# A change to a kernel

A Trainium2 kernel in Tile. Each change is traced through the code before it is run; then its result is given, and at the end why.

## The inputs

From the reference program:

~~~python
D_MODEL = 1024
BATCH = 1
SEQ = 1024
DEPTH = 1
CHUNK = 64
HEAD_DIM = 64
N_HEADS_A = 8
N_HEADS_B = 8
D_A = N_HEADS_A * HEAD_DIM
D_B = N_HEADS_B * HEAD_DIM
D_MIX = D_A + D_B
N_LEFT_CHUNKS = 8
BAND_CHUNKS = N_LEFT_CHUNKS + 1
REL_CLIP = 128
Q_BLOCK = 128
D_FF = 2816
CONV_WIDTH = 3
LN_EPS = 1e-5
DEEPNORM_ALPHA = (2.0 * DEPTH) ** 0.25
DEEPNORM_BETA = (8.0 * DEPTH) ** -0.25
PROJ_COLS = 3 * D_A + N_HEADS_A + 3 * D_B
SPLITS = (D_A, 2 * D_A, 3 * D_A, 3 * D_A + N_HEADS_A,
          3 * D_A + N_HEADS_A + D_B, 3 * D_A + N_HEADS_A + 2 * D_B)
GRID_W = 64
CTX_LEN = 256
N_MIXERS = 3
EPS = 1e-6
D_FF_2 = 4 * D_MODEL
N_DIRS = 2
GLA_HEADS = 4
GLA_DK = D_MODEL // 2
GLA_DV = D_MODEL
GLA_HK = GLA_DK // GLA_HEADS
GLA_HV = GLA_DV // GLA_HEADS
GLA_IN = 2 * GLA_DK + 2 * GLA_DV
GLA_GATE_RANK = 16
GLA_TAU = 16.0
GLA_CHUNK = 64
MLSTM_HEADS = 4
MLSTM_INNER = 2 * D_MODEL
MLSTM_HD = MLSTM_INNER // MLSTM_HEADS
MLSTM_QKV_BLOCK = 4
MLSTM_CONV = 4
MLSTM_CHUNK = 64
def setup_inputs(seed=0):
    out = dict(first_inputs(seed))
    for name, value in second_inputs(seed + 1).items():
        if name != "x":
            out[name + "_2"] = value
    return out
def setup_inputs(seed=0):
    import zlib
    import numpy as np
    out = dict(_drawn_inputs(seed))
    spreads = {}
    factors = {'rel_bias': 5.62,
     'conv_b': 5.966,
     'ctx_2': 3.249,
     'c_ctx_2': 5.108,
     'ada_b_2': 3.26,
     'norm1_g_2': 7.005,
     'norm2_g_2': 19.476,
     'gla_b_a_2': 5.903,
     'gla_g_head_2': 8.0,
     'final_g_2': 7.728}
    for name, (base, spread) in spreads.items():
        noise = np.random.default_rng([zlib.crc32(name.encode()), seed]).standard_normal(out[name].shape)
        drawn = base * np.exp(spread * noise) if base else spread * noise
        out[name] = jnp.asarray(drawn.astype(out[name].dtype))
    for name, factor in factors.items():
        out[name] = (out[name] * factor).astype(out[name].dtype)
    return out
~~~

## The kernel

This version passes the check below. Parts that the changes do not touch are left out, as marked.

~~~python
# ... lines 1 to 5 stand in the diff
from concourse import mybir
from concourse.masks import make_identity
F32 = mybir.dt.float32
F32R = mybir.dt.float32r
BF16 = mybir.dt.bfloat16
AF = mybir.ActivationFunctionType
ALU = mybir.AluOpType
PSUM = bass.MemoryType.PSUM
P = 128
D = 1024
T = 1024
NT = T // P
KD = D // P
# ... lines 19 to 22 left out
DFF = 2816
NCH = DFF // P
NMLP = 4096 // P
# ... lines 26 to 28 left out
CTXL = 256
HV = 256
QSC = 128.0 ** -0.5
TAU = 16.0
def drain(gen):
    for _ in gen:
        pass
def merge(gens):
    live = [[g, float(total), 0.0] for g, total in gens]
    while live:
        s = min(live, key=lambda e: e[2] / e[1])
        try:
            s[2] += next(s[0]) or 1.0
        except StopIteration:
            live.remove(s)
def build(tc, I, out, dbg=None, stop=None):
    nc = tc.nc
    PE, ACT, DVE, POOL, SP = nc.tensor, nc.scalar, nc.vector, nc.gpsimd, nc.sync
    ctx = ExitStack()
    def pool(stack, name, bufs, **kw):
        return stack.enter_context(tc.tile_pool(name=name, bufs=bufs, **kw))
    const = pool(ctx, "const", 1)
    actp = pool(ctx, "act", 1)
    rawp = pool(ctx, "wraw", 4)
    wp = pool(ctx, "wsplit", 4)
    banks = {}
    def set_banks(st, n, plan):
        banks.clear()
# ... lines 57 to 72 stand in the diff
            DVE.tensor_tensor(out=l, in0=raw, in1=h, op=ALU.subtract)
        else:
            ACT.activation(h, raw, AF.Identity, scale=scale)
            DVE.scalar_tensor_tensor(out=l, in0=raw, scalar=scale, in1=h, op0=ALU.mult, op1=ALU.subtract)
    def wlist(name):
        a = I[name]
        n = int(np.prod(a.shape[:-2]))
        if len(a.shape) == 4:
            a = a.rearrange("a b p n -> (a b) p n")
        return [a[i] for i in range(n)]
    def w_get(ap, n=P):
        m = ap.shape[-1] // 2
        out = []
        for i in range(2):
            r = rawp.tile([P, m], F32, tag="raw", name="raw")
            SP.dma_start(out=r, in_=ap[:, i * m:i * m + m])
            h = wp.tile([P, m], F32R, tag="wh", name="wh")
            l = wp.tile([P, m], F32R, tag="wl", name="wl")
            split(r, h, l)
            out += [(h[:, c:c + n], l[:, c:c + n]) for c in range(0, m, n)]
        return out
    def mm3(o, ah, al, bh, bl, first, last):
        PE.matmul(out=o, lhsT=ah, rhs=bh, start=first, stop=False)
        PE.matmul(out=o, lhsT=ah, rhs=bl, start=False, stop=False)
        PE.matmul(out=o, lhsT=al, rhs=bh, start=False, stop=last)
# ... lines 98 to 101 left out
    cs = const.tile([P, 16], F32, name="cs")
    convc = const.tile([P, 2 * NCH, 4], F32, name="convc")
    m2d = tc.dram_tile([P, D], F32, name="m2d")
    m5d = tc.dram_tile([P, D], F32, name="m5d")
    def ada(v, c0, n, ar, ac):
        accs = [ac.tile([P, n], F32, tag="acc", name="ada_acc")]
        if v < 2:
            accs.append(ac.tile([P, n], F32, tag="acc2", name="ada_acc2"))
# ... lines 110 to 117 left out
                    x = ac.tile([P, n], F32, tag="prod", name="ada_prod", bufs=2)
# ... lines 119 to 143 left out
    def attention_phase():
        st = ExitStack()
# ... lines 146 to 189 left out
        zt = f1.tile([P, NT * 8], F32, name="zt")
# ... lines 191 to 210 left out
            r = rawp.tile([P, 512], F32, tag="raw", name="raw")
# ... lines 212 to 216 left out
        for k in range(KD):
            r = pp.tile([P, T], F32, tag="P", name="xraw")
# ... lines 219 to 230 left out
            kc = slice(k % 4 * P, k % 4 * P + P)
            for half in range(2):
                c = slice(half * 512, half * 512 + 512)
                mm3(pq[half], qh[:, kc], ql[:, kc], hi[:, k, c], lo[:, k, c], k == 0, k == KD - 1)
                mm3(pk[half], kh[:, kc], kl[:, kc], hi[:, k, c], lo[:, k, c], k == 0, k == KD - 1)
        identb = f1.tile([P, P], BF16, name="identb")
        maskb = f1.tile([P, P], BF16, name="maskb")
        for t, n in ((cs, "cs"), (convc, "conv"), (ng, "norms"), (adab, "ada_b_p"), (ghead, "ghead")):
            SP.dma_start(out=t, in_=I[n])
        make_identity(nc, ident)
        DVE.tensor_copy(out=identb, in_=ident)
        POOL.memset(maskb, 0.0)
        POOL.affine_select(out=maskb, in_=maskb, pattern=[[-1, P]], compare_op=ALU.is_ge, fill=BIG, base=0, channel_multiplier=1)
        POOL.memset(ones, 1.0)
        sel8 = f1.tile([64, 8], F32R, name="sel8")
        selt = f1.tile([64, 8], F32, name="selt")
        DVE.tensor_copy(out=selt, in_=ident[0:64, 0:8])
        DVE.tensor_copy(out=selt[32:64], in_=ident[32:64, 32:40])
        DVE.tensor_copy(out=sel8, in_=selt)
        bf = f1.tile([8, 1], F32, name="bf")
        SP.dma_start(out=bf, in_=I["b_forget"])
# ... lines 252 to 254 left out
        cums = f1.tile([64, T], F32R, name="cums")
        def forget_sums():
            fa = pp.tile([P, T], F32, tag="P", name="fa")[0:8]
            fb = pp.tile([P, T], F32, tag="P", name="fb")[0:8]
            POOL.memset(cums.bitcast(F32), 0.0)
            for half in range(2):
                c = slice(half * 512, half * 512 + 512)
# ... lines 262 to 268 stand in the diff
            ACT.activation(fa, fa, AF.Exp, scale=-1.0)
            ACT.activation(fa, fa, AF.Ln, bias=1.0)
            DVE.tensor_tensor(out=fb, in0=fb, in1=fa, op=ALU.subtract)
            DVE.tensor_tensor_scan(out=fa, data0=ones[0:8].to_broadcast([8, T]), data1=fb, initial=0.0, op0=ALU.mult, op1=ALU.add)
            ACT.copy(cums[0:8], fa)
            DVE.tensor_tensor(out=cums[32:40], in0=fa, in1=cums[0:8], op=ALU.subtract)
        bias = {}
        def make_bias(h):
            bt = bp.tile([P, T], F32, tag="bias", name="bias")
            if h >= 8:
                for half in range(2):
                    c = slice(half * 512, half * 512 + 512)
                    psum = acc("S")
                    PE.matmul(out=psum, lhsT=sel8[:, h - 8:h - 7].to_broadcast([64, P]), rhs=cums[:, c], start=True, stop=True)
                    ACT.copy(bt[:, c], psum)
            else:
                SP.dma_start(out=bt[:, 0:640], in_=I["relb"][h])
                POOL.tensor_scalar(out=bt[:, 0:640], in0=bt[:, 0:640], scalar1=-1.0, scalar2=0.0, op0=ALU.mult, op1=ALU.add)
                POOL.memset(bt[0:64, 576:640], BIG)
                POOL.memset(bt[64:128, 0:64], BIG)
            bias[h] = bt
        Pt = {}
        yacc = {}
        def keys(h, t):
            return 0 if h >= 8 else max(0, t - 4)
        def stage_qk(h, j, i):
# ... lines 295 to 297 left out
            rows = slice(0, 64) if h % 2 == 0 else slice(64, 128)
# ... lines 299 to 301 left out
            Pm = pp.tile([P, T], F32, tag="P", name="P")
# ... lines 303 to 305 left out
            for n, (c0, c1) in enumerate(zip(cuts, cuts[1:])):
                S = acc("S", c1 - c0)
                kc = slice(k0 * P + c0, k0 * P + c1)
                PE.matmul(out=S, lhsT=X[:, tq], rhs=Y[:, kc], start=True, stop=False)
                diag = h >= 8 and c1 == W
                PE.matmul(out=S, lhsT=X[rows, tq], rhs=Dk[rows, kc], start=False, stop=not diag)
                if diag:
                    PE.matmul(out=S[:, c1 - c0 - P:c1 - c0], lhsT=identb, rhs=maskb, start=False, stop=True)
                DVE.tensor_tensor_reduce(out=Pm[:, c0:c1], in0=S, in1=bias[h][:, b0 + c0:b0 + c1], scale=1.0,
                                         scalar=BIG if n == 0 else mx[:, 3:4], op0=ALU.add, op1=ALU.min,
                                         accum_out=mx[:, 0:1] if c1 == W else mx[:, 3:4])
            ACT.activation(Pm[:, 0:W], Pm[:, 0:W], AF.Exp, bias=mx[:, 0:1], scale=-1.0, accum_out=mx[:, 1:2])
            DVE.reciprocal(out=mx[:, 2:3], in_=mx[:, 1:2])
            POOL.tensor_scalar(out=Pm[:, 0:W], in0=Pm[:, 0:W], scalar1=mx[:, 2:3], scalar2=0.0, op0=ALU.mult, op1=ALU.add)
            Pt[h, t] = Pm
        def items(h, j):
# ... lines 322 to 327 left out
            for kb, qs in [(kb, (0, 1)) for kb in full] + [(kb, (i,)) for kb, i in part]:
                n = P * len(qs)
                if used + n > 512:
                    grans.append((cur, used))
                    cur, used = [], 0
                cur.append((kb, qs, used))
                used += n
            grans.append((cur, used))
            return grans
        def stage_t(h, j, gran):
            cur, used = gran
            tp = acc("ptp")
            for kb, qs, off in cur:
# ... lines 341 to 347 stand in the diff
            DVE.tensor_tensor(out=pl[:, 0:used], in0=tp[:, 0:used], in1=ph[:, 0:used], op=ALU.subtract)
# ... lines 349 to 355 stand in the diff
                lhsT = V[kb][:, h % 4].rearrange("p a d -> p (a d)")
                w = P * len(qs)
                o = yps[:, qs[0] * P:qs[0] * P + w]
                for m, part in enumerate(pt):
                    PE.matmul(out=o, lhsT=lhsT, rhs=part[:, off:off + w], start=(first and n == 0 and m == 0),
                              stop=(last and n == len(cur) - 1 and m == 1))
        def stage_y(h, j):
            yps = yacc.pop((h, j))
            p, r, c = h // 2, (h % 2) * 64, slice(j * 256, j * 256 + 256)
            rows = slice(r, r + 64)
            tmp = sm.tile([64, 256], F32, tag="ytmp", name="ytmp", bufs=2)
            ACT.copy(tmp, yps[64:128])
            y = sm.tile([P, 256], F32, tag="ysum", name="ysum", bufs=2)
            DVE.tensor_tensor(out=y[rows], in0=yps[0:64], in1=tmp, op=ALU.add)
            if p < 7 or stop == "attn":
                SP.dma_start(out=ydram[p][rows, c], in_=y[rows])
            else:
                kk = (p + 4) % 8
                split(y[rows], hi[rows, kk, c], lo[rows, kk, c])
        vdone = [0]
        feed = [iter(())]
        def need_v(n):
            while vdone[0] < n:
                next(feed[0])
        pend = deque()
        pvdone = [0]
        def pv_next():
            cur, g, pt, first, last = pend.popleft()
            need_v(8 * (cur[0] // 4) + 2 * cur[1] + 2)
            stage_pv(*cur, g, pt, first, last)
            if last:
# ... lines 387 to 400 left out
        def attn():
            for n, cur in enumerate(units):
                yield from ahead(2 * n + AHEAD + 1)
                grans = items(*cur)
                for gi, g in enumerate(grans):
                    pt = stage_t(*cur, g)
                    pend.append((cur, g, pt, gi == 0, gi == len(grans) - 1))
                    if gi == 0:
                        yield from ahead(2 * n + AHEAD + 2)
# ... lines 410 to 424 left out
        def projections(p):
            if p % 2 == 0:
                while pvdone[0] < 8 * p:
                    yield 300
                for c in v_proj(p // 2):
                    vdone[0] += 1
                    yield c
                if p == 0:
                    forget_sums()
# ... lines 434 to 440 stand in the diff
        mod = modulation()
        def some(gen, n):
            for _ in range(n):
                try:
                    yield next(gen)
                except StopIteration:
                    return
        def split_y(p):
            kk = (p + 4) % 8
# ... lines 450 to 456 stand in the diff
                    while pvdone[0] < 8 * i + 8:
                        yield 1
                    split_y(i)
                    yield 1
        for p in range(8):
            feed[0] = projections(p)
            merge([(some(mod, 13), 13), (until_pair(), attn_cost(p)), (feed[0], 20801 * ((p % 2 == 0) + (p < 7)) + 1), (split_ys(p), 6)])
        return st
    st = attention_phase()
    if stop == "attn":
        for p in range(8):
            for c in (slice(0, 512), slice(512, T)):
                r = rawp.tile([P, 512], F32, tag="raw", name="raw")
                SP.dma_start(out=r, in_=ydram[p][:, c])
                SP.dma_start(out=dbg["y"][(p + 4) % 8][:, c], in_=r)
# ... lines 472 to 475 left out
    resp = pool(ctx, "res", 1)
    res = [resp.tile([P, D], F32, name=f"res{t}") for t in range(NT)]
    small = pool(ctx, "small", 4)
    x2d = [tc.dram_tile([P, D], F32, name=f"x2d{t}") for t in range(NT)]
    hd = [tc.dram_tile([P, D], F32, name=f"hd{t}") for t in range(NT)]
    s0d = tc.dram_tile([8, P, HV], F32, name="s0d")
    def toks(t):
        return slice(t * P, t * P + P)
    def rstd_of(v, eps, scale=1.0):
        t = small.tile([P, 2], F32, tag="rstd", name="rstd")
        DVE.tensor_scalar(out=t[:, 0:1], in0=v, scalar1=scale, scalar2=eps, op0=ALU.mult, op1=ALU.add)
        POOL.tensor_tensor(out=t[:, 1:2], in0=t[:, 0:1], in1=mhalf, op=ALU.pow)
# ... lines 488 to 500 stand in the diff
        ss = small.tile([P, 1], F32, tag="ss", name="ss")
        ACT.activation(junk, r, AF.Square, accum_out=ss)
        return rstd_of(ss, eps, 1.0 / n)
    def transposed(src, t, hi_t=None, lo_t=None, full=None, scale=None, shift=None, use="xtp"):
        hi_t = hi if hi_t is None else hi_t
        lo_t = lo if lo_t is None else lo_t
        for b in range(2):
# ... lines 508 to 514 stand in the diff
                    k = 4 * b + j
                    ACT.activation(full[:, k, :], tp[:, j * P:j * P + P], AF.Identity, bias=shift[:, k:k + 1], scale=scale[:, k:k + 1])
                o = full[:, 4 * b:4 * b + 4, :]
            h = hi_t[:, 4 * b:4 * b + 4, toks(t)]
            if full is None:
                ACT.copy(h, o)
            else:
                POOL.tensor_scalar(out=h, in0=o, scalar1=1.0, scalar2=0.0, op0=ALU.mult, op1=ALU.add)
            DVE.tensor_tensor(out=lo_t[:, 4 * b:4 * b + 4, toks(t)], in0=o, in1=h, op=ALU.subtract)
    def bcast(dst, name, row=0):
        a = I[name]
        SP.dma_start(out=dst, in_=a[row:row + 1, :].to_broadcast([P, D]))
    def square_product(wname, wo, done, scale=None, ks=range(KD)):
        W = I[wname]
        for half in range(2):
            ws = []
            for k in ks:
                r = wo.tile([P, 512], F32, tag="raw", name="woraw", bufs=2)
                SP.dma_start(out=r, in_=W[k, half])
                h = wo.tile([P, 512], F32R, tag="h", name="woh")
                l = wo.tile([P, 512], F32R, tag="l", name="wol")
                split(r, h, l, None if scale is None else scale[:, k:k + 1])
                ws.append((h, l))
            for t in range(NT):
                psum = acc("sq")
                for i, k in enumerate(ks):
                    mm3(psum, hi[:, k, toks(t)], lo[:, k, toks(t)], *ws[i], i == 0, i == KD - 1)
# ... lines 542 to 547 left out
    def gate_weights():
# ... lines 549 to 551 left out
        SP.dma_start(out=ba, in_=I["b_a"])
        for d in range(2):
            r = rawp.tile([96, 512], F32, tag="raw", name="a2raw")
            for i in range(3):
                SP.dma_start(out=r[32 * i:32 * i + 32], in_=I["a2"][:, d, :])
            ACT.copy(a2s[:, d, :], r)
            DVE.tensor_tensor(out=a2s[32:64, d, :], in0=r[32:64], in1=a2s[32:64, d, :], op=ALU.subtract)
    def low_rank(hs, ht, c0, n):
# ... lines 560 to 566 stand in the diff
    def gates(hs, h, c0, n, e, with_q):
        m = n // P
        ts = slice(c0 // P, c0 // P + m)
        t12, eq, ek = [], [], []
        for d in range(2):
            b = ba[:, 4 * d + h:4 * d + h + 1]
            z = acc("z", n)
            PE.matmul(out=z, lhsT=a2s[:, d, h * P:h * P + P], rhs=hs[:, c0:c0 + n], start=True, stop=True)
# ... lines 575 to 578 left out
            DVE.tensor_scalar(out=t2, in0=z, scalar1=b, scalar2=0.0, op0=ALU.add, op1=ALU.min)
            t12.append((t1, t2))
        for t1, t2 in t12:
            ACT.activation(t1, t1, AF.Ln, bias=1.0)
        for d, (t1, t2) in enumerate(t12):
            DVE.tensor_tensor(out=t2, in0=t2, in1=t1, op=ALU.subtract)
            for t in range(m):
                DVE.tensor_tensor_scan(out=t1[:, toks(t)], data0=ones.to_broadcast([P, P]), data1=t2[:, toks(t)], initial=0.0, op0=ALU.mult, op1=ALU.add)
            t3 = t1.rearrange("p (t s) -> p t s", s=P)
            DVE.tensor_copy(out=e[d][:, 2, ts], in_=t3[:, :, 63])
            DVE.tensor_tensor(out=e[d][:, 3, ts], in0=t3[:, :, 127], in1=e[d][:, 2, ts], op=ALU.subtract)
            ACT.activation(e[d][:, 0:2, ts], e[d][:, 2:4, ts], AF.Exp, scale=1.0 / TAU)
            DVE.tensor_tensor(out=t3, in0=t3, in1=e[d][:, 2, ts].unsqueeze(2).to_broadcast([P, m, P]), op=ALU.subtract)
            if d == 1:
                DVE.tensor_tensor(out=t1, in0=t2, in1=t1, op=ALU.subtract)
            if with_q:
                q = ge.tile([P, n], F32, tag="q", name="eq")
                ACT.activation(q, t1, AF.Exp, scale=1.0 / TAU)
                eq.append(q)
            k = ge.tile([P, n], F32, tag="k", name="ek")
            ACT.activation(k, t1, AF.Exp, scale=-1.0 / TAU)
            ek.append(k)
        return eq, ek
    def tile_factors(e, nt):
        for d in range(2):
            if d == 0:
                DVE.tensor_tensor(out=e[d][:, 2, 0:nt - 1], in0=e[d][:, 0, 1:nt], in1=e[d][:, 1, 0:nt - 1], op=ALU.mult)
            else:
                DVE.tensor_tensor(out=e[d][:, 2, 1:nt], in0=e[d][:, 0, 1:nt], in1=e[d][:, 1, 0:nt - 1], op=ALU.mult)
    def decays():
        return [gs.tile([P, 4, NT], F32, tag=f"e{d}", name="e") for d in range(2)]
    def feature_product(w, ah, al, N):
        w = w_get(w)
        for c0 in range(0, N, 512):
            c = slice(c0, min(N, c0 + 512))
            psum = acc("fp", c.stop - c0)
            for k in range(KD):
                mm3(psum, *w[k], ah[:, k, c], al[:, k, c], k == 0, k == KD - 1)
            yield c0 // 512, psum
    def token_product(w2, ah, al, nt, n=HV):
        w = [a for half in w2 for a in w_get(half, n)]
        for t in range(nt):
            psum = acc("tokp", n)
            for k in range(KD):
                mm3(psum, ah[:, k, toks(t)], al[:, k, toks(t)], *w[k], k == 0, k == KD - 1)
            yield t, psum
    def k_tokens(kts, bufs=None):
# ... lines 626 to 632 stand in the diff
    def context(st):
        nonlocal gc, gt, ge, gv, gs
        gc = pool(st, "cc", 1)
        gt, ge, gv, gs = (pool(st, n, b) for n, b in (("gtc", 2), ("gec", 4), ("gvc", 4), ("gsc", 2)))
        gate_weights()
        ch = gc.tile([P, KD, CTXL], F32R, name="ctx_h")
        cl = gc.tile([P, KD, CTXL], F32R, name="ctx_l")
        hs = gc.tile([96, CTXL], F32R, name="ctx_hs")
        for t in range(2):
            x, f = res[6], res[7]
            SP.dma_start(out=x, in_=I["ctx"][toks(t), :])
            rs = rms_of(x, f)
            ACT.activation(x, x, AF.Identity, scale=rs)
            transposed(x, t, ch, cl, f.rearrange("p (k t) -> p k t", k=KD), vec["gsc"], vec["shc"], use="ctp")
            yield 900
        ht = [gc.tile([P, 32], F32, name=f"ctx_ht{t}") for t in range(2)]
        def decay(h):
            e = decays()
            _, ek = gates(hs, h, 0, CTXL, e, False)
            tile_factors(e, 2)
            return e, ek
        def states(h, ek, v, e):
            kts = []
            for d in range(2):
# ... lines 657 to 659 left out
                DVE.tensor_scalar(out=ek[d], in0=ek[d], scalar1=fin, scalar2=None, op0=ALU.mult)
                DVE.tensor_scalar(out=ek[d][:, toks(a)], in0=ek[d][:, toks(a)], scalar1=step, scalar2=None, op0=ALU.mult)
                kts += [ek[d][:, toks(t)] for t in range(2)]
            k = k_tokens(kts, 1)
            yield 500
            psum = acc("dS", 2 * HV)
            for d in range(2):
                for t in range(2):
                    PE.matmul(out=psum[:, d * HV:d * HV + HV], lhsT=k[:, toks(2 * d + t)], rhs=v[t], start=(t == 0), stop=(t == 1))
            for d in range(2):
                s = gt.tile([P, HV], F32, tag="t1", name="S0")
                ACT.copy(s, psum[:, d * HV:d * HV + HV])
                SP.dma_start(out=s0d[2 * h + d], in_=s)
            yield 1700
        for h in range(4):
            v = []
            def values():
                for t, psum in token_product(Wgv[2 * h:2 * h + 2] if h else Wgv0, ch, cl, 2, HV if h else HV + 32):
                    v.append(gv.tile([P, HV], F32, tag="v", name="vctx"))
                    ACT.copy(v[t], psum[:, 0:HV])
                    if h == 0:
                        ACT.copy(ht[t], psum[:, HV:HV + 32])
                    yield 2600
            if h == 0:
                yield from values()
                low_rank(hs, ht, 0, CTXL)
                ahead = decay(0)
            else:
                yield from values()
            e, ek = ahead
            if h < 3:
                ahead = decay(h + 1)
            yield 300
            for _, psum in feature_product(Wg[2 * h + 1], ch, cl, CTXL):
                for d in range(2):
                    DVE.tensor_tensor(out=ek[d], in0=psum, in1=ek[d], op=ALU.mult)
                yield 2600
# ... lines 697 to 703 stand in the diff
        bcast(g, "ln1_g")
        bcast(b, "ln1_b")
        junk = aux.tile([P, D], BF16, name="junk")
        mv = {}
        def done(t, half, psum):
            c = slice(half * 512, half * 512 + 512)
            if half == 0:
                mv[t] = aux.tile([P, 6], F32, name=f"mv{t}")
                SP.dma_start(out=res[t], in_=I["x"][toks(t), :])
# ... lines 713 to 719 stand in the diff
    mixed()
    def dump_res(key):
        for t in range(NT):
            SP.dma_start(out=dbg[key][toks(t), :], in_=res[t])
        ctx.close()
    if stop == "x1":
        return dump_res("x1")
    def up(w, name):
        w = w_get(w)
        psum = acc("up", T)
        for half in range(2):
            c = slice(half * 512, half * 512 + 512)
# ... lines 732 to 737 stand in the diff
            SP.dma_start(out=r, in_=wds[2 * ch + half])
            if by_col is not None:
                POOL.tensor_tensor(out=r, in0=r, in1=by_col[:, half * 512:half * 512 + 512], op=ALU.mult)
            h = wdp.tile([P, 512], F32R, tag="h", name="wdh")
            l = wdp.tile([P, 512], F32R, tag="l", name="wdl")
            split(r, h, l)
            return h, l
        def one(t, half, ws):
            psum = acc("down")
            for n, ch in enumerate(chs):
                gh, gl = g[ch]
                mm3(psum, gh[:, toks(t)], gl[:, toks(t)], *ws[n], n == 0, n == len(chs) - 1)
            evac(t, half, psum)
        if tile_outer:
            ws = [[load(ch, half) for ch in chs] for half in range(2)]
            for t in range(NT):
                for half in range(2):
                    one(t, half, ws[half])
                yield t
        else:
            for half in range(2):
                ws = [load(ch, half) for ch in chs]
                for t in range(NT):
                    one(t, half, ws)
# ... lines 762 to 768 stand in the diff
        gp = pool(st, "gp", 4)
        wdr = pool(st, "wdr", 2)
        cp = pool(st, "cp", 2)
        Wu, Wd = wlist("w_up"), wlist("w_down")
        groups = [list(range(i, min(i + 3, NCH))) for i in range(1, NCH, 3)]
        groups = [[0]] + groups
        def conv(psum, i, tag):
            o = cp.tile([P, T], F32, tag=tag, name="conv")
# ... lines 777 to 783 stand in the diff
                r = res[t][:, half * 512:half * 512 + 512]
                if n == 0:
                    DVE.scalar_tensor_tensor(out=r, in0=r, scalar=ALPHA, in1=psum, op0=ALU.mult, op1=ALU.add)
                elif n < len(groups) - 1:
                    DVE.tensor_tensor(out=r, in0=r, in1=psum, op=ALU.add)
                else:
                    if half == 0:
                        mv[t] = sums()
                    add_sum(r, psum, r, mv[t][:, half:half + 1])
                    if half == 1:
                        norm2(t)
# ... lines 795 to 800 stand in the diff
                gb.extend(gp.tile([P, D], F32, tag=c, name=f"ln2{c}") for c in ("gh", "gl"))
                bcast(gb[0], "ln2_g")
                bcast(gb[1], "ln2_b")
                junk.append(wdr.tile([P, D], BF16, tag="r", name="junk"))
            layer_norm(res[t], mv[t], *gb, junk[0])
            if stop != "x2":
                SP.dma_start(out=x2d[t], in_=res[t])
        def norm1(t):
            xn = cp.tile([P, D], F32, tag="cg", name="xn")
            rs = rms_of(res[t], junk[0])
            POOL.tensor_scalar(out=xn, in0=res[t], scalar1=rs, scalar2=0.0, op0=ALU.mult, op1=ALU.add)
            full = cp.tile([P, KD, P], F32, tag="cv", name="full")
            transposed(xn, t, full=full, scale=vec["gs1"], shift=vec["sh1"])
        def first_values():
            for t, psum in token_product(Wgv0, hi, lo, NT, HV + 32):
                ACT.copy(v0[t], psum[:, 0:HV])
                DVE.tensor_copy(out=ht[t], in_=psum[:, HV:HV + 32])
                yield
        def modulation():
            for v in range(2, 6):
                for c in range(0, D, 256):
# ... lines 822 to 832 stand in the diff
            o = gp.tile([P, T], F32R, tag="gh", name="gh"), gp.tile([P, T], F32R, tag="gl", name="gl")
            split(cv, *o)
            return o
        prev = iter(())
        for n, chs in enumerate(groups):
            last = n == len(groups) - 1
            g = {ch: halved(gated(ch)) for ch in (chs[:1] if last else chs)}
            if last:
                wait = {ch: gated(ch) for ch in chs[1:]}
                drain(prev)
                g.update({ch: halved(cv) for ch, cv in wait.items()})
            prev = down(chs, g, Wd, wdr, wdp, evac(n), last)
            if not last:
                next(prev)
                if n < len(groups) - 2:
# ... lines 848 to 857 left out
    ht = [r[:, 512:544] for r in res]
    v0 = [r[:, D - HV:D] for r in res]
# ... lines 860 to 862 left out
    gla_st = ExitStack()
    set_banks(gla_st, "g", {"z": (1, 2, "z hps"), "att": (1, 1, "att"), "kt": (1, 1, "ktp"), "mm": (1, 2, "fp tokp"), "dS": (1, 1, "dS"), "o": (1, 1, "o")})
# ... lines 865 to 869 left out
    POOL.affine_select(out=mask2[:, 0, :], in_=mask2[:, 0, :], pattern=[[1, P]], compare_op=ALU.is_ge, fill=0.0, base=0, channel_multiplier=-1)
    POOL.affine_select(out=mask2[:, 1, :], in_=mask2[:, 1, :], pattern=[[-1, P]], compare_op=ALU.is_ge, fill=0.0, base=0, channel_multiplier=1)
    hs = gc.tile([96, T], F32R, name="hs")
    head = {}
    def prepare(h):
        G = [([], [], e) for e in decays()]
        for c0 in range(0, T, 512):
# ... lines 877 to 882 left out
        for i, psum in feature_product(Wg[2 * h], hi, lo, T):
# ... lines 884 to 886 left out
        for i, psum in feature_product(Wg[2 * h + 1], hi, lo, T):
# ... lines 888 to 891 left out
        for t, psum in token_product(Wgv[2 * h:2 * h + 2], hi, lo, NT) if h else ():
            v.append(gv.tile([P, HV], F32, tag="v", name="v"))
# ... lines 894 to 897 left out
    def scan(h):
# ... lines 899 to 907 left out
        kt = {}
# ... lines 909 to 924 left out
        for t in range(NT):
# ... lines 926 to 942 left out
            DVE.tensor_scalar(out=dst, in0=o, scalar1=rs, scalar2=None, op0=ALU.mult)
    def gate_out(h):
        for t, psum in token_product(Wgr[2 * h:2 * h + 2], hi, lo, NT):
            s = gs.tile([P, HV], F32, tag="sil", name="sil")
            ACT.activation(s, psum, AF.Silu)
            dst = res[t][:, h * HV:h * HV + HV]
            DVE.tensor_tensor(out=dst, in0=dst, in1=s, op=ALU.mult)
# ... lines 950 to 957 left out
    def o_projection():
        st = ExitStack()
        set_banks(st, "o", {"sq": (1, 4, "sq"), "tp": (1, 4, "xtp")})
        for t in range(NT):
            transposed(res[t], t)
        wo = pool(st, "wo", 8)
        aux = pool(st, "aux", 1)
        aux2 = pool(st, "aux2", 2)
        m = aux.tile([P, D], F32, name="m2b")
        SP.dma_start(out=m, in_=m2d)
        def done(t, half, psum):
            c = slice(half * 512, half * 512 + 512)
            r = res[t]
            x = aux2.tile([P, 512], F32, tag="x", name="x2res")
            SP.dma_start(out=x, in_=x2d[t][:, c])
            DVE.tensor_tensor(out=r[:, c], in0=psum, in1=m[:, c], op=ALU.mult)
# ... lines 974 to 980 stand in the diff
                transposed(xn, t, full=full, scale=vec["gs2"], shift=vec["sh2"])
        drain(square_product("w_o", wo, done, scale=ghead))
        st.close()
    o_projection()
    if stop == "h":
# ... lines 986 to 1004 stand in the diff
                r = res[t][:, c]
                if n == 0:
# ... lines 1007 to 1020 stand in the diff
                        rs = rstd_of(ss[t][:, 2:3], EPS, 1.0 / D)
                        for c in (slice(0, 512), slice(512, D)):
                            r = res[t][:, c]
                            DVE.scalar_tensor_tensor(out=r, in0=r, scalar=rs, in1=fg[:, c], op0=ALU.mult, op1=ALU.mult)
# ... lines 1025 to 1035 stand in the diff
            drain(down(chs, g, W2, wdr, wdp, evac(n), n == last, m5 if n == last else None))
        st.close()
    mlp()
    ctx.close()
def tiles_of(w, cols):
    a = w[:, cols]
    n = a.shape[1]
    return np.ascontiguousarray(a.reshape(KD, P, n).transpose(1, 0, 2).reshape(P, KD * n))
def halves(w, cols):
    a = w[:, cols]
    n = a.shape[1]
    return np.ascontiguousarray(a.reshape(2, 4, P, n).transpose(0, 2, 1, 3).reshape(2, P, 4 * n))
def by_part(v):
    return np.ascontiguousarray(v.reshape(8, P).T)
def cut(w):
    return np.ascontiguousarray(w.reshape(-1, P, 2, 512).transpose(0, 2, 1, 3))
def layout(inp):
# ... lines 1053 to 1056 left out
    o["xT"] = np.ascontiguousarray(x.T).reshape(KD, P, T)
# ... lines 1058 to 1115 left out
~~~

## The check

Each version is built for the chip and then run in the instruction-level simulator with its race detector on. The run must end, and the outputs must be finite and agree with the reference within bounds. A version can fail by a data race, a semaphore race, a deadlock, NaN or inf, wrong values, a read of memory that it has not written, or a refusal by the build. The simulator fills memory that was never written with NaN and refuses most reads of bytes that still belong to an earlier tile. Tile gives a tile its slot at its first write; tiles of one tag take their slots in the order in which the code first writes them, while other ready work may be reordered; a deadlock over slots is found when the kernel is built. The race detector takes semaphore waits and drains, with what follows from them, as order. Queue order serves between TensorE's matmuls and transposes, except in the row-tile case below; on another engine it does not order a compute instruction's write after an earlier compute instruction's read, whatever the distance. It also counts as data races, when nothing orders them, two engines on one PSUM bank and 32-partition quadrant, reads included; two matmuls from different row tiles of one tiling mode into one bank and quadrant; and two Pool instructions in which different Q7 cores both read or both write the same 16 partitions, the cores being counted from each operand's start partition. A wait on an engine's compute instruction covers its earlier compute instructions. Most reads of SBUF or PSUM bytes last written under another tensor's name are refused, padding included.

## Change 1, to the kernel above

~~~diff
--- before.py
+++ after.py
@@ -1,5 +1,5 @@
 from collections import deque
-from contextlib import ExitStack
+from contextlib import ExitStack, nullcontext
 import numpy as np
 import concourse.bass as bass
 import concourse.tile as tile
@@ -57,16 +57,22 @@
         for tag, (width, bufs, uses) in plan.items():
             pl = pool(st, f"ps{n}{tag}", bufs, space=PSUM)
             for u in uses.split():
-                banks[u] = (pl, tag, 512 * width)
+                banks.setdefault(u, deque()).append((pl, tag, 512 * width))
     def acc(use, n=512):
-        pl, tag, width = banks[use]
+        pl, tag, width = banks[use][0]
+        banks[use].rotate(-1)
         return pl.tile([P, width], F32, tag=tag, name=use)[:, 0:n]
+    def exp_tables(after):
+        with tc.issue_after(after.ins):
+            ACT.preload_act_table_set("natural_log_exp_and_others")
     ident = const.tile([P, P], F32, name="ident")
     ones = const.tile([P, 1], F32, name="ones")
     mhalf = const.tile([P, 1], F32, name="mhalf")
     POOL.memset(mhalf, -0.5)
     hi = actp.tile([P, KD, T], F32R, name="act_hi")
     lo = actp.tile([P, KD, T], F32R, name="act_lo")
+    def transpose(o, a):
+        PE.transpose(out=o, in_=a, identity=ident)
     def split(raw, h, l, scale=None):
         if scale is None:
             ACT.copy(h, raw)
@@ -262,7 +268,7 @@
                 zps = acc("S")
                 for t in range(4):
                     tt = 4 * half + t
-                    PE.transpose(out=zps[0:8, t * P:t * P + P], in_=zt[:, tt * 8:tt * 8 + 8], identity=ident)
+                    transpose(zps[0:8, t * P:t * P + P], zt[:, tt * 8:tt * 8 + 8])
                 z8 = zps[0:8, :]
                 ACT.activation(fa[:, c], z8, AF.Abs, bias=bf)
                 DVE.tensor_scalar(out=fb[:, c], in0=z8, scalar1=bf, scalar2=0.0, op0=ALU.add, op1=ALU.min)
@@ -341,7 +347,7 @@
                 for n, i in enumerate(qs):
                     t = 2 * j + i
                     kk = (kb - keys(h, t)) * P
-                    PE.transpose(out=tp[:, off + n * P:off + n * P + P], in_=Pt[h, t][:, kk:kk + P], identity=ident)
+                    transpose(tp[:, off + n * P:off + n * P + P], Pt[h, t][:, kk:kk + P])
             ph = ptp.tile([P, 512], F32R, tag="ph", name="ph")
             pl = ptp.tile([P, 512], F32R, tag="pl", name="pl")
             ACT.copy(ph[:, 0:used], tp[:, 0:used])
@@ -349,7 +355,7 @@
             return ph, pl
         def stage_pv(h, j, gran, pt, first, last):
             if first:
-                yacc[h, j] = acc("y", 256)
+                yacc[h, j] = acc("proj" if h >= 14 and j % 2 else "y", 256)
             yps = yacc[h, j]
             cur, used = gran
             for n, (kb, qs, off) in enumerate(cur):
@@ -434,7 +440,7 @@
             if p < 7:
                 yield from qk_proj(p + 1)
         def modulation():
-            ACT.activation(cs, cs, AF.Silu)
+            exp_tables(ACT.activation(cs, cs, AF.Silu))
             for v in range(2):
                 for c in range(0, D, 256):
                     yield from ada(v, c, 256, ar, f1)
@@ -450,7 +456,8 @@
             for c in (slice(0, 512), slice(512, T)):
                 y = rawp.tile([P, 512], F32, tag="raw", name="yl")
                 SP.dma_start(out=y, in_=ydram[p][:, c])
-                split(y, hi[:, kk, c], lo[:, kk, c])
+                ACT.copy(hi[:, kk, c], y)
+                POOL.tensor_tensor(out=lo[:, kk, c], in0=y, in1=hi[:, kk, c], op=ALU.subtract)
         def split_ys(p):
             if p == 7 and stop != "attn":
                 for i in range(7):
@@ -488,13 +495,13 @@
         return t[:, 1:2]
     def sums():
         return small.tile([P, 6], F32, tag="mv", name="mv")
-    def layer_norm(r, mv, g, b, junk):
+    def layer_norm(r, mv, g, b, junk, eng=None):
         DVE.tensor_scalar(out=mv[:, 2:3], in0=mv[:, 0:1], scalar1=mv[:, 1:2], scalar2=-1.0 / D, op0=ALU.add, op1=ALU.mult)
         ACT.activation(junk, r, AF.Square, bias=mv[:, 2:3], accum_out=mv[:, 3:4])
         rs = rstd_of(mv[:, 3:4], LN_EPS, 1.0 / D)
         POOL.tensor_scalar(out=r, in0=r, scalar1=mv[:, 2:3], scalar2=rs, op0=ALU.add, op1=ALU.mult)
         DVE.tensor_tensor(out=r, in0=r, in1=g, op=ALU.mult)
-        DVE.tensor_tensor(out=r, in0=r, in1=b, op=ALU.add)
+        (eng or DVE).tensor_tensor(out=r, in0=r, in1=b, op=ALU.add)
     def add_sum(o, a, b, s):
         DVE.tensor_tensor_reduce(out=o, in0=a, in1=b, scale=1.0, scalar=0.0, op0=ALU.add, op1=ALU.add, accum_out=s)
     def rms_of(r, junk, eps=EPS, n=D):
@@ -508,7 +515,8 @@
             tp = acc(use)
             for j in range(4):
                 k = 4 * b + j
-                PE.transpose(out=tp[:, j * P:j * P + P], in_=src[:, k * P:k * P + P], identity=ident)
+                with tc.high_priority():
+                    transpose(tp[:, j * P:j * P + P], src[:, k * P:k * P + P])
             o = tp.rearrange("p (k t) -> p k t", k=4)
             if full is not None:
                 for j in range(4):
@@ -560,7 +568,7 @@
         c = slice(c0, c0 + n)
         psum = acc("hps", n)[0:32]
         for t in range(n // P):
-            PE.transpose(out=psum[:, toks(t)], in_=ht[c0 // P + t], identity=ident)
+            transpose(psum[:, toks(t)], ht[c0 // P + t])
         ACT.copy(hs[0:32, c], psum)
         ACT.copy(hs[32:64, c], psum)
         DVE.tensor_tensor(out=hs[64:96, c], in0=psum, in1=hs[0:32, c], op=ALU.subtract)
@@ -626,7 +634,7 @@
         n = len(kts) * P
         tp = acc("ktp", n)
         for i, kt in enumerate(kts):
-            PE.transpose(out=tp[:, toks(i)], in_=kt, identity=ident)
+            transpose(tp[:, toks(i)], kt)
         k = gs.tile([P, n], F32, tag="ktok", name="ktok", bufs=bufs)
         ACT.copy(k, tp)
         return k
@@ -697,7 +705,7 @@
             yield from states(h, ek, v, e)
     def mixed():
         st = ExitStack()
-        set_banks(st, "m", {"tp": (1, 2, "xtp"), "sq": (1, 3, "sq"), "c": (1, 2, "z hps fp tokp"), "ct": (1, 1, "ctp ktp dS")})
+        set_banks(st, "m", {"c": (1, 2, "z hps fp tokp"), "ct": (1, 1, "ctp ktp dS"), "tp": (1, 2, "xtp"), "sq": (1, 3, "sq")})
         wo = pool(st, "wo", 8)
         aux = pool(st, "aux", 1)
         g, b = aux.tile([P, D], F32, name="ln1g"), aux.tile([P, D], F32, name="ln1b")
@@ -713,7 +721,7 @@
                 POOL.tensor_scalar(out=res[t], in0=res[t], scalar1=ALPHA, scalar2=0.0, op0=ALU.mult, op1=ALU.add)
             add_sum(res[t][:, c], psum, res[t][:, c], mv[t][:, half:half + 1])
             if half == 1:
-                layer_norm(res[t], mv[t], g, b, junk)
+                layer_norm(res[t], mv[t], g, b, junk, POOL if t < 6 else DVE)
                 transposed(res[t], t)
         merge([(square_product("w_out", wo, done, ks=(4, 5, 6, 7, 0, 1, 2, 3)), 83200), (context(st), CTXSHARE)])
         st.close()
@@ -732,6 +740,75 @@
             for k in range(KD):
                 mm3(psum[:, c], *w[k], hi[:, k, c], lo[:, k, c], k == 0, k == KD - 1)
         return psum
+    H1, H2 = slice(0, 512), slice(512, T)
+    def token_sums(tx, tmp):
+        for j in range(2):
+            b = {}
+            for n, (k, c) in enumerate(((j, H1), (j, H2), (j + 2, H1), (j + 2, H2))):
+                b[n] = tmp()
+                (DVE if n % 2 else POOL).tensor_tensor(out=b[n], in0=hi[:, k, c], in1=lo[:, k, c], op=ALU.add)
+            b11, b12, b21, b22 = (b[n] for n in range(4))
+            t3 = tmp()
+            POOL.tensor_tensor(out=t3, in0=b22, in1=b12, op=ALU.subtract)
+            DVE.tensor_tensor(out=b12, in0=b12, in1=b11, op=ALU.subtract)
+            DVE.tensor_tensor(out=b22, in0=b22, in1=b12, op=ALU.subtract)
+            POOL.tensor_tensor(out=b21, in0=b21, in1=b22, op=ALU.subtract)
+            split(b12, hi[:, j, H2], lo[:, j, H2])
+            for n, t in enumerate((b22, t3, b21)):
+                split(t, tx[0][:, n, j, :], tx[1][:, n, j, :])
+    def up_pair(wa, wb, tx, tmp, c1, c2, last):
+        def raw(w):
+            r = rawp.tile([P, 512], F32, tag="raw", name="raw")
+            SP.dma_start(out=r, in_=w)
+            return r
+        def parts(r):
+            n = r.shape[-1]
+            h, l = (wp.tile([P, n], F32R, tag=t, name=t) for t in ("wh", "wl"))
+            with tc.issue_after(last[0].ins) if last else nullcontext():
+                last[:] = [ACT.copy(h, r)]
+            DVE.tensor_tensor(out=l, in0=r, in1=h, op=ALU.subtract)
+            return lambda i: (h[:, i * P:i * P + P], l[:, i * P:i * P + P])
+        ra, pa, rb, pb = raw(wa[:, 0:512]), raw(wa[:, 512:D]), raw(wb[:, 0:512]), raw(wb[:, 512:D])
+        a11, a12, a21, a22 = ra[:, 0:256], ra[:, 256:512], rb[:, 0:256], rb[:, 256:512]
+        A, PA, A22, PB = parts(ra), parts(pa), parts(a22), parts(pb)
+        POOL.tensor_tensor(out=a22, in0=a22, in1=a21, op=ALU.add)
+        POOL.tensor_tensor(out=a21, in0=a11, in1=a21, op=ALU.subtract)
+        POOL.tensor_tensor(out=a11, in0=a22, in1=a11, op=ALU.subtract)
+        POOL.tensor_tensor(out=a12, in0=a12, in1=a11, op=ALU.subtract)
+        S24, S31 = parts(ra), parts(rb)
+        th, tl = tx
+        def prod(o, w, i0, x, start, stop=False):
+            for j in range(2):
+                mm3(o, *w(i0 + j), *x(j), start and j == 0, stop and j == 1)
+        def plain(o, w, c, start, stop):
+            for i in range(4):
+                mm3(o, *w(i), hi[:, 4 + i, c], lo[:, 4 + i, c], start and i == 0, stop and i == 3)
+        def act(k, c):
+            return lambda j: (hi[:, k + j, c], lo[:, k + j, c])
+        def sums(n):
+            return lambda j: (th[:, n, j, :], tl[:, n, j, :])
+        p1, s5 = tmp(), tmp()
+        def group(*steps):
+            o = acc("up")
+            for n, (f, *args) in enumerate(steps):
+                f(o, *args, n == 0, n == len(steps) - 1)
+            return o
+        def add(o, a, b, eng=DVE):
+            eng.tensor_tensor(out=o, in0=a, in1=b, op=ALU.add)
+        ACT.copy(p1, group((prod, A, 0, act(0, H1))))
+        add(c1[:, H1], group((prod, A, 2, act(2, H1)), (plain, PA, H1)), p1)
+        add(c2[:, H1], group((plain, PB, H1), (prod, A22, 0, sums(2))), p1)
+        add(c2[:, H2], group((plain, PB, H2)), p1)
+        add(c1[:, H2], group((plain, PA, H2), (prod, S24, 2, act(2, H2))), p1)
+        ACT.copy(s5, group((prod, S31, 2, act(0, H2))))
+        add(c1[:, H2], c1[:, H2], s5, POOL)
+        add(c2[:, H2], c2[:, H2], s5, POOL)
+        s6 = tmp()
+        ACT.copy(s6, group((prod, S24, 0, sums(0))))
+        add(c1[:, H2], c1[:, H2], s6, POOL)
+        add(s6, group((prod, S31, 0, sums(1))), s6)
+        add(c2[:, H1], c2[:, H1], s6, POOL)
+        add(c2[:, H2], c2[:, H2], s6, POOL)
     def down(chs, g, wds, wdr, wdp, evac, tile_outer, by_col=None):
         def load(ch, half):
             r = wdr.tile([P, 512], F32, tag="r", name="wdraw")
@@ -762,7 +839,7 @@
                 yield half
     def ffn():
         st = ExitStack()
-        set_banks(st, "f", {"mm": (1, 2, "down"), "tp": (1, 2, "xtp ada"), "big": (2, 2, "up tokp")})
+        set_banks(st, "f", {"mm": (1, 2, "down"), "tp": (1, 2, "xtp ada"), "big2": (2, 1, "up tokp"), "big": (2, 1, "up tokp")})
         wdp = pool(st, "wdp", 6)
         ar = pool(st, "ar", 2)
         ac = pool(st, "ac", 1)
@@ -777,7 +854,7 @@
             c = convc[:, i, :]
             ACT.activation(o, psum, AF.Identity, scale=c[:, 2:3], bias=c[:, 3:4])
             DVE.scalar_tensor_tensor(out=o[:, 1:T], in0=psum[:, 0:T - 1], scalar=c[:, 1:2], in1=o[:, 1:T], op0=ALU.mult, op1=ALU.add)
-            DVE.scalar_tensor_tensor(out=o[:, 2:T], in0=psum[:, 0:T - 2], scalar=c[:, 0:1], in1=o[:, 2:T], op0=ALU.mult, op1=ALU.add)
+            seen.append(DVE.scalar_tensor_tensor(out=o[:, 2:T], in0=psum[:, 0:T - 2], scalar=c[:, 0:1], in1=o[:, 2:T], op0=ALU.mult, op1=ALU.add))
             return o
         def evac(n):
             def f(t, half, psum):
@@ -795,6 +872,7 @@
             return f
         gb = []
         mv = {}
+        seen = []
         junk = []
         def norm2(t):
             if not gb:
@@ -822,11 +900,14 @@
                     yield from ada(v, c, 256, ar, ac)
         mod = modulation()
         def gated(ch):
-            for _ in range(7):
-                next(mod, None)
             cv = conv(up(Wu[2 * ch], "uv"), 2 * ch, "cv")
             cg = conv(up(Wu[2 * ch + 1], "ug"), 2 * ch + 1, "cg")
-            ACT.activation(cg, cg, AF.Gelu_apprx_tanh)
+            with tc.issue_after(seen[-1].ins):
+                for _ in range(7):
+                    next(mod, None)
+            gelu = ACT.activation(cg, cg, AF.Gelu_apprx_tanh)
+            if ch == NCH - 1:
+                exp_tables(gelu)
             DVE.tensor_tensor(out=cv, in0=cv, in1=cg, op=ALU.mult)
             return cv
         def halved(cv):
@@ -974,7 +1055,7 @@
             DVE.tensor_tensor(out=r[:, c], in0=r[:, c], in1=x, op=ALU.add)
             if half == 1:
                 SP.dma_start(out=hd[t], in_=r)
-                xn = aux2.tile([P, D], F32, tag="xn", name="xn2")
+                xn = aux2.tile([P, D], F32, tag="xn", name="xn2", bufs=3)
                 full = aux2.tile([P, KD, P], F32, tag="full", name="full2")
                 rs = rms_of(r, xn)
                 POOL.tensor_scalar(out=xn, in0=r, scalar1=rs, scalar2=0.0, op0=ALU.mult, op1=ALU.add)
@@ -986,19 +1067,19 @@
         return dump_res("h")
     def mlp():
         st = ExitStack()
-        set_banks(st, "p", {"big": (2, 2, "up"), "mm": (1, 4, "down")})
-        gp = pool(st, "gp2", 4)
+        set_banks(st, "p", {"big": (1, 5, "up"), "mm": (1, 3, "down")})
+        gp = pool(st, "gp2", 2)
         wdr = pool(st, "wdr2", 2)
-        wdp = pool(st, "wdp2", 6)
-        rp = pool(st, "rp2", 2)
+        wdp = pool(st, "wdp2", 4)
+        rp = pool(st, "rp2", 3)
+        tp = pool(st, "tp2", 3)
         fc = pool(st, "fc2", 1)
         W1, W2 = wlist("mlp_w1"), wlist("mlp_w2")
-        groups = [[0, 1]] + [list(range(i, i + 3)) for i in range(2, NMLP, 3)]
+        groups = [[i, i + 1] for i in range(0, NMLP, 2)]
         last = len(groups) - 1
-        m5 = fc.tile([P, D], F32, name="m5b")
-        SP.dma_start(out=m5, in_=m5d)
-        fg = fc.tile([P, D], F32, name="fg")
-        bcast(fg, "final_g")
+        tx = [fc.tile([P, 3, 2, 512], F32R, name=n) for n in ("txh", "txl")]
+        def tmp():
+            return tp.tile([P, 512], F32, tag="t", name="tmp")
         def evac(n):
             def f(t, half, psum):
                 c = slice(half * 512, half * 512 + 512)
@@ -1007,14 +1088,14 @@
                     return ACT.copy(r, psum)
                 DVE.tensor_tensor(out=r, in0=r, in1=psum, op=ALU.add)
                 if n == last - 1:
-                    h = rp.tile([P, 512], F32, tag="h", name="hres")
+                    h = wdr.tile([P, 512], F32, tag="r", name="hres")
                     SP.dma_start(out=h, in_=hd[t][:, c])
                     DVE.tensor_tensor(out=r, in0=r, in1=m5[:, c], op=ALU.mult)
                     POOL.tensor_tensor(out=r, in0=r, in1=h, op=ALU.add)
                 elif n == last:
                     if half == 0:
                         ss[t] = small.tile([P, 3], F32, tag="ss2", name="ss2")
-                    sq = rp.tile([P, 512], F32, tag="h", name="sq")
+                    sq = wdr.tile([P, 512], F32, tag="r", name="sq")
                     ACT.activation(sq, r, AF.Square, accum_out=ss[t][:, half:half + 1])
                     if half == 1:
                         DVE.tensor_tensor(out=ss[t][:, 2:3], in0=ss[t][:, 0:1], in1=ss[t][:, 1:2], op=ALU.add)
@@ -1025,11 +1106,27 @@
                             SP.dma_start(out=out[toks(t), c], in_=r)
             return f
         ss = {}
+        m5 = fc.tile([P, D], F32, name="m5b")
+        SP.dma_start(out=m5, in_=m5d)
+        fg = None
+        early = []
+        def whole():
+            if not early:
+                r = gp.tile([P, T], F32, tag=("gh", "gl")[len(order) % 2], name="sums")
+                order.append(0)
+                early.extend((r[:, H1], r[:, H2]))
+            return early.pop(0)
+        order, seq = [], []
+        token_sums(tx, whole)
         for n, chs in enumerate(groups):
             g = {}
-            for ch in chs:
-                r = rp.tile([P, T], F32, tag="r", name="relu")
-                ACT.activation(r, up(W1[ch], "u"), AF.Relu)
+            cs = [rp.tile([P, T], F32, tag="r", name="u") for _ in chs]
+            up_pair(*(W1[ch] for ch in chs), tx, tmp, *cs, seq)
+            if n == last:
+                fg = rp.tile([P, D], F32, tag="r", name="fg")
+                bcast(fg, "final_g")
+            for ch, r in zip(chs, cs):
+                ACT.activation(r, r, AF.Relu)
                 ACT.activation(r, r, AF.Square)
                 g[ch] = gp.tile([P, T], F32R, tag="gh", name="gh"), gp.tile([P, T], F32R, tag="gl", name="gl")
                 split(r, *g[ch])
~~~

### Trace

1. Hunks in order.
- Import of `nullcontext`.
- `banks[u]` becomes a rotating deque. `exp_tables` and a `transpose` wrapper are added; the wrapper replaces five calls, one under `tc.high_priority()`.
- `stage_pv`: `yacc` comes from use "proj" for h ≥ 14 and odd j.
- Table preload after Silu.
- `split_y`: `lo` is written by POOL.
- `layer_norm`: the last add goes to POOL for t < 6.
- `mixed`: PSUM plan reordered.
- New `token_sums` and `up_pair`: tags raw, wh, wl, t, use "up", `tx`, `hi`/`lo`.
- `ffn`: "big" (2,2) becomes "big2" and "big", each (2,1). `mod` steps move behind the convs. Preload after the Gelu of ch 21.
- `xn` gets bufs 3.
- `mlp`: new pools and banks, groups of two, `hres`/`sq` on wdr tag r, `fg` on rp tag r, `whole` on gh/gl.

2. PSUM counts. mixed: 2+1+2+3 = 8. ffn: 2+2+2+2 = 8. mlp: 5+3 = 8. In ffn "uv" takes big2 and "ug" takes big, ch after ch. Each is 1024 wide for `acc("up", T)` and is read out by `conv` before its tag is asked for again. "tokp" rotates its own deque, and `first_values` copies each tile out before yielding.

3. `acc("proj", 256)`. The attention plan is left out, so the key and its bufs cannot be read. `projections(7)` issues nothing, since p is odd and not below 7, so no printed code competes for those banks while heads 14 and 15 accumulate. The tile spans whole banks, so the single `start` still clears only its own bits. In `stage_y`, ACT reads partitions 64:128 and DVE reads 0:64, which are different quadrants.

4. `token_sums` algebra. B11, B12, B21, B22 are k-blocks {0,1} or {2,3} by H1 or H2.
- `t3` = B22−B12 = T3, written before `b12` and `b22` are overwritten.
- `b12` = B12−B11 = T1; `b22` = B22−T1 = T2; `b21` = B21−T2 = −T4.
- `tx` index 0, 1, 2 holds T2, T3, −T4, and T1 replaces `hi/lo[:, j, H2]`.
Does j=0's overwrite of block 0 spoil j=1? j=1 reads blocks 1 and 3 only. Both j write all three n, so every byte of `tx` is written before `sums(n)` reads it.

5. `whole` slots, gh and gl with 2 each.
- j=0: b11, b12 in tile0 (gh); b21, b22 in tile1 (gl); t3 in tile2.H1 (gh).
- j=1: b11 in tile2.H2; b12, b21 in tile3 (gl); b22, t3 in tile4 (gh, the third).
Tile4 needs tile0 released. The last reader of tile0 is `split(b12, ...)` of j=0, which depends on nothing in j=1. No cycle forms.

6. `up_pair` algebra. The POOL lines give `a22` = A22+A21 = S1, `a21` = A11−A21 = S3, `a11` = S1−A11 = S2, `a12` = A12−S2 = S4. So `ra` = [S2, S4] and `rb` = [S3, S1]. With p1 = A11·B11, s5 = S1·T1 (S31 index 2 on `act(0, H2)`), P6 = S2·T2 and P7 = S3·T3:
- c1.H1 = A12·B21 + plain + p1.
- c2.H1 = plain − A22·T4 + p1 + P6 + P7.
- c1.H2 = plain + S4·B22 + p1 + s5 + P6; the add of `s6` is traced before P7 joins it.
- c2.H2 = plain + p1 + s5 + P6 + P7.
Expanding c1.H2: (A12−S2)B22 + A11B11 + S1(B12−B11) + S2(B22−B12+B11) = A12B22 + A11B12. The other three follow the same Winograd identities. `plain` covers blocks 4 to 7, which are untouched. `start` falls on the first matmul of each group only. The extra fp32 sums add a few roundings.

7. In-place hazards. POOL overwrites `ra` and `rb` after ACT and DVE read them in `parts`. DVE's `add(s6, group, s6)` overwrites `s6` after POOL read it. Both are write-after-read pairs on pool tiles across engines, traced outside any critical section, so Tile places waits from the access history. The Trainium skill, GPSIMD Engine Reference, warns that consecutive Pool instructions do not order different Q7 cores. Every new Pool operand starts at partition 0 over 128 partitions, so each core rereads its own 16. No new POOL operand lies in PSUM: the POOL adds take `c1`, `c2`, `s5`, `s6`, and groups are read by ACT or DVE, one engine each.

8. `up_pair` slots.
- raw (4): ra, pa, rb, pb fill it; the next pair waits for S24 and S31.
- wh/wl (4): A, PA, A22, PB, then S24 needs one release. A is last read in group 2, and groups 1 to 4 fit the five "up" banks without S24. S31 needs a second release; the latest candidate, PA, ends in group 5, which needs S24 only.
- The `issue_after` chain A→PA→A22→PB→S24→S31→next A follows write order, and the `p1` copy is outside it.
- t (3): p1, s5, s6 are written in that order.
- rp r (3): n=0 takes two. At n=1 the second tile needs c1 of n=0, freed by `split`. At n=15, c1, c2 and `fg` make three live tiles, which fit.
Apart from the waits of S24 and S31, which point forward to groups that do not need the waiting tile, each wait points backwards in program order.

9. `down` with pairs. For n < 15, two h/l tiles per half sit in 4 slots. At n=15 `tile_outer` holds 2×2 = 4, equal to the slots. wdr r (2): each `wdraw` is freed by its split, and `hres` (n=14) and `sq` (n=15) live for one `evac` call. gh/gl: two per group in 2 slots, freed by the previous `down`. `m5` and `fg` are bound and loaded before the closures read them.

10. SBUF in `mlp`, bytes per partition.
- Phase: gp 16384, wdr 4096, wdp 16384, rp 12288, tp 6144, tx 24576, m5 4096 = 83968, against 81920 before.
- Resident: hi/lo 65536, raw 8192, wh/wl 16384, res 32768 = 122880.
- Printed const tiles come to about 1344 and `small` to about 512.
The total is about 208704. The Trainium skill, SBUF — State Buffer, gives about 208 KiB usable, 212992, which leaves about 4288 for `ng`, `adab`, `ghead` and `vec`, whose shapes are left out. In `o_projection` the phase grows from 60 to 64 KiB (wo 36, m 4, x 4, xn 12, full 8), well under this.

11. `gated`. The step count stays 7 per channel, and all 22 calls precede the last `down`, so `norm1` sees the same vectors. `seen[-1]` is an earlier DVE instruction, so the edge points backwards. The `ada` body is left out.

12. Preloads and operands. The Trainium skill, ScalarE: Activation LUTs, states that this set holds exp and ln and that the compiler puts a load before any activation needing one. The preload is pinned behind Silu and behind the last Gelu. The bodies of `preload_act_table_set` and `high_priority` are not printed. On float32r as a POOL input the Trainium skill does not say; `transposed` has POOL writing it, and in `split_y` ACT writes `hi` first. In `layer_norm`, `r` and `b` are SBUF tiles from partition 0.

13. Weighing. No printed line yields a certain fault. What stays possible is a build refusal, from the 4 KiB margin, the "proj" key or an unprinted call, and after that a slot deadlock on "proj". The riskiest new access is the in-place rewrite of `ra` and `rb`; it is closed by `A, PA, A22, PB = parts(ra), parts(pa), parts(a22), parts(pb)` being traced before the POOL lines. The version is expected to pass.

Verdict before the run: it passes the check (chance of passing: 75 in 100).

### Result

The version passed the check.

## Why change 1 passed

A near version deadlocked:

~~~text
DeadlockException: Deadlock detected!
Tile wh_18819 (needed by I-18821, InstTensorCopy from kernel.py::78) is waiting for a slot of tag 'wh' (without tag= or offset=, a tile's tag is its name) of pool 'wsplit' (bufs=4); all of that tag's slots are held by wh_18800, wh_18804, wh_18809, wh_18814.
Tile wdh_19269 (needed by I-19271, InstTensorCopy from kernel.py::78) is waiting for a slot of tag 'h' of pool 'wdp2' (bufs=4); all of that tag's slots are held by wdh_18951, wdh_18957, wdh_19027, wdh_19033.
Tile wdraw_19343 (needed by I-19344, InstDMACopy from kernel.py::818) is waiting for a slot of tag 'r' of pool 'wdr2' (bufs=2); all of that tag's slots are held by wdraw_19267, wdraw_19273.
[cut]
~~~

From that version to this one (the hunks that bear on the fault; 2 others are left out):

~~~diff
--- before.py
+++ after.py
@@ -757,27 +757,24 @@
             for n, t in enumerate((b22, t3, b21)):
                 split(t, tx[0][:, n, j, :], tx[1][:, n, j, :])
-    def up_pair(wa, wb, tx, tmp, c1, c2):
-        def raw(n=512):
-            return rawp.tile([P, n], F32, tag="raw", name="raw")
-        def parts(r, n=512):
+    def up_pair(wa, wb, tx, tmp, c1, c2, last):
+        def raw(w):
+            r = rawp.tile([P, 512], F32, tag="raw", name="raw")
+            SP.dma_start(out=r, in_=w)
+            return r
+        def parts(r):
+            n = r.shape[-1]
             h, l = (wp.tile([P, n], F32R, tag=t, name=t) for t in ("wh", "wl"))
-            split(r, h, l)
+            with tc.issue_after(last[0].ins) if last else nullcontext():
+                last[:] = [ACT.copy(h, r)]
+            DVE.tensor_tensor(out=l, in0=r, in1=h, op=ALU.subtract)
             return lambda i: (h[:, i * P:i * P + P], l[:, i * P:i * P + P])
-        ra, rb, pa, pb, s12, s4 = raw(), raw(), raw(), raw(), raw(), raw(256)
-        SP.dma_start(out=ra, in_=wa[:, 0:512])
-        SP.dma_start(out=rb, in_=wb[:, 0:512])
-        SP.dma_start(out=pa, in_=wa[:, 512:D])
+        ra, pa, rb, pb = raw(wa[:, 0:512]), raw(wa[:, 512:D]), raw(wb[:, 0:512]), raw(wb[:, 512:D])
         a11, a12, a21, a22 = ra[:, 0:256], ra[:, 256:512], rb[:, 0:256], rb[:, 256:512]
-        POOL.tensor_tensor(out=s12[:, 0:256], in0=a21, in1=a22, op=ALU.add)
-        POOL.tensor_tensor(out=s12[:, 256:512], in0=s12[:, 0:256], in1=a11, op=ALU.subtract)
-        A = parts(ra)
-        S12 = parts(s12)
-        PA = parts(pa)
+        A, PA, A22, PB = parts(ra), parts(pa), parts(a22), parts(pb)
+        POOL.tensor_tensor(out=a22, in0=a22, in1=a21, op=ALU.add)
         POOL.tensor_tensor(out=a21, in0=a11, in1=a21, op=ALU.subtract)
-        S3A22 = parts(rb)
-        POOL.tensor_tensor(out=s4, in0=a12, in1=s12[:, 256:512], op=ALU.subtract)
-        S4 = parts(s4, 256)
-        SP.dma_start(out=pb, in_=wb[:, 512:D])
-        PB = parts(pb)
+        POOL.tensor_tensor(out=a11, in0=a22, in1=a11, op=ALU.subtract)
+        POOL.tensor_tensor(out=a12, in0=a12, in1=a11, op=ALU.subtract)
+        S24, S31 = parts(ra), parts(rb)
         th, tl = tx
         def prod(o, w, i0, x, start, stop=False):
@@ -801,14 +798,14 @@
         ACT.copy(p1, group((prod, A, 0, act(0, H1))))
         add(c1[:, H1], group((prod, A, 2, act(2, H1)), (plain, PA, H1)), p1)
-        add(c2[:, H1], group((plain, PB, H1), (prod, S3A22, 2, sums(2))), p1)
+        add(c2[:, H1], group((plain, PB, H1), (prod, A22, 0, sums(2))), p1)
         add(c2[:, H2], group((plain, PB, H2)), p1)
-        add(c1[:, H2], group((plain, PA, H2), (prod, S4, 0, act(2, H2))), p1)
-        ACT.copy(s5, group((prod, S12, 0, act(0, H2))))
+        add(c1[:, H2], group((plain, PA, H2), (prod, S24, 2, act(2, H2))), p1)
+        ACT.copy(s5, group((prod, S31, 2, act(0, H2))))
         add(c1[:, H2], c1[:, H2], s5, POOL)
         add(c2[:, H2], c2[:, H2], s5, POOL)
         s6 = tmp()
-        ACT.copy(s6, group((prod, S12, 2, sums(0))))
+        ACT.copy(s6, group((prod, S24, 0, sums(0))))
         add(c1[:, H2], c1[:, H2], s6, POOL)
-        add(s6, group((prod, S3A22, 0, sums(1))), s6)
+        add(s6, group((prod, S31, 0, sums(1))), s6)
         add(c2[:, H1], c2[:, H1], s6, POOL)
         add(c2[:, H2], c2[:, H2], s6, POOL)
~~~

The tightest place is tag `wh`: six tiles per `up_pair`, four slots. The deciding rule comes from the check's description: tiles of one tag are first written in code order, and by the message a fifth waits for a held slot.

The near version wrote A, S12, PA, S3A22, S4, PB. A is freed after group 2 and S4 takes its slot. PB then waits. The id gaps 4, 5, 5, 5 from wh_18800 to wh_18819 match the lines between the `parts` calls, so the holders are likely S12, PA, S3A22 and S4, and wh_18819 is likely PB. Group 3, `group((plain, PB, H1), (prod, S3A22, 2, sums(2)))`, opens with PB. The last reads of the holders are in groups 7, 5, 8 and 5, whose "up" tiles are written after group 3's. The wdh and wdraw waits likely follow from this stall.

`A, PA, A22, PB = parts(ra), parts(pa), parts(a22), parts(pb)` breaks the cycle. Groups 1 to 4 need only these four and free A, A22 and PB. `S24, S31 = parts(ra), parts(rb)` are first read in groups 5 and 6. Whether the `issue_after` chain is also needed is not run.

The trace in hindsight. Step 10 is false in its sizes, and step 13's 4 KiB margin repeats the error. `token_product(Wgv0, hi, lo, NT, HV + 32)` needs eight pieces of 288 columns from four `w_get` tiles, so those raw, wh and wl tiles are 576 columns wide, and a tag's slots are sized to its largest tile. That makes raw 9216 and wh/wl 18432 bytes, the total about 211776 and the margin about 1216, not 4288. The other steps hold. Step 8 decided it: it listed the `wh` order and showed that groups 1 to 4 run without S24, and that S31 has a release available. Step 13 quoted the right line but credited it with guarding the in-place rewrite, and did not rank the `wh` slots as the main risk. Steps 3, 10 and 11 rested on left-out lines: the attention plan, four tile shapes and `ada`; step 12 rested on the preload call, whose body is not printed. The result settles the "proj" key, that the tiles fit in SBUF, and the build's acceptance of float32r as a POOL input; it settles nothing about the chip.

To carry over. When a function writes more tiles of one tag than the pool has slots, list the write order and each tile's last reader. Check that each extra tile's slot is freed by work that comes before that tile's own first use, counting the write order of the PSUM tag too.
